# Software-pipelined start of the expert units: the first unit's gather, gate/up products and SiLU interleaved on the tensor and scalar engines, with the pair loops shifted by one unit

A Trainium2 kernel in raw Bass, reviewed for correctness before it was run.

## The reference

~~~python
import jax, jax.numpy as jnp
from jax import lax
import numpy as np
D_MODEL = 2048
BATCH = 1
SEQ = 512
DEPTH = 1
CONV_GROUPS = 8
CONV_WIDTH = D_MODEL // 2
CONV_K = 3
SGU_GROUPS = 8
SGU_WIDTH = D_MODEL // 2
SGU_GROUP_DIM = SGU_WIDTH // SGU_GROUPS
CHUNK = 128
N_BRANCH = 2
BRANCH_WIDTH = CONV_WIDTH
D_IN = 3 * CONV_WIDTH + 2 * SGU_WIDTH + N_BRANCH * D_MODEL
N_EXPERT_GROUPS = 4
EXPERTS_PER_GROUP = 8
N_EXPERTS = N_EXPERT_GROUPS * EXPERTS_PER_GROUP
TOP_K = 2
D_EXPERT = D_MODEL // 4
MOE_BLOCK = 128
EPS = 1e-6
kernel_name = "hybrid_conv_sgu_hmoe_block"
def rmsnorm(x, g):
    xf = x.astype(jnp.float32)
    y = xf * lax.rsqrt(jnp.mean(xf * xf, axis=-1, keepdims=True) + EPS)
    return (y * g.astype(jnp.float32)).astype(x.dtype)
def layernorm(x, g, b):
    xf = x.astype(jnp.float32)
    mu = jnp.mean(xf, axis=-1, keepdims=True)
    xc = xf - mu
    var = jnp.mean(xc * xc, axis=-1, keepdims=True)
    y = xc * lax.rsqrt(var + EPS)
    return (y * g.astype(jnp.float32) + b.astype(jnp.float32)).astype(x.dtype)
def hybrid_mixer(xn, w_in, b_gate, conv_w, ln_v_g, ln_v_b, sgu_w, sgu_b, w_branch, w_out):
    bsz, s, _ = xn.shape
    proj = xn @ w_in
    c_pre, b_post, xa, z, gates = jnp.split(
        proj, [CONV_WIDTH, 2 * CONV_WIDTH, 3 * CONV_WIDTH, 3 * CONV_WIDTH + 2 * SGU_WIDTH], axis=-1)
    xc = c_pre * xa
    xp = jnp.pad(xc, ((0, 0), (CONV_K - 1, 0), (0, 0)))
    conv = conv_w[0] * xp[:, 0:s]
    for k in range(1, CONV_K):
        conv = conv + conv_w[k] * xp[:, k:k + s]
    y_a = b_post * conv
    z = jax.nn.gelu(z)
    u, v = jnp.split(z, 2, axis=-1)
    v = layernorm(v, ln_v_g, ln_v_b)
    v = v.reshape(bsz, s // CHUNK, CHUNK, SGU_GROUPS, SGU_GROUP_DIM)
    causal = jnp.tril(jnp.ones((CHUNK, CHUNK), dtype=bool))
    ws = jnp.where(causal[None], sgu_w, jnp.zeros_like(sgu_w))
    mixed = jnp.einsum('gts,bnsgc->bntgc', ws, v) + sgu_b.T[:, :, None]
    y_b = u * mixed.reshape(bsz, s, SGU_WIDTH)
    branches = jnp.stack([y_a, y_b], axis=2)
    br = jnp.einsum('bsrw,rwd->bsrd', branches, w_branch)
    g = jax.nn.sigmoid(gates + b_gate).reshape(bsz, s, N_BRANCH, D_MODEL)
    merged = jnp.sum(g * br, axis=2)
    return merged @ w_out
def hier_moe(xn, router_g, router_g_b, router_e, router_e_b, w_gate, w_up, w_down):
    bsz, s, d = xn.shape
    n = bsz * s
    xt = xn.reshape(n, d)
    g_logits = (xt @ router_g + router_g_b).astype(jnp.float32)
    g_prob = jax.nn.softmax(g_logits, axis=-1)
    g_idx = jnp.argmax(g_logits, axis=-1)
    g_w = jnp.take_along_axis(g_prob, g_idx[:, None], axis=1)[:, 0]
    e_logits = (xt @ router_e + router_e_b).astype(jnp.float32).reshape(n, N_EXPERT_GROUPS, EXPERTS_PER_GROUP)
    e_sel = jnp.take_along_axis(e_logits, g_idx[:, None, None], axis=1)[:, 0]
    e_prob = jax.nn.softmax(e_sel, axis=-1)
    top_w, top_i = lax.top_k(e_prob, TOP_K)
    top_w = top_w / jnp.sum(top_w, axis=-1, keepdims=True)
    expert_id = (g_idx[:, None] * EXPERTS_PER_GROUP + top_i).astype(jnp.int32)
    weight = (g_w[:, None] * top_w).astype(xt.dtype)
    a = n * TOP_K
    flat_e = expert_id.reshape(a)
    flat_tok = jnp.repeat(jnp.arange(n, dtype=jnp.int32), TOP_K)
    flat_w = weight.reshape(a)
    order = jnp.argsort(flat_e)
    sorted_e = flat_e[order]
    counts = jnp.bincount(flat_e, length=N_EXPERTS).astype(jnp.int32)
    start = jnp.cumsum(counts) - counts
    padded = (counts + MOE_BLOCK - 1) // MOE_BLOCK * MOE_BLOCK
    pad_end = jnp.cumsum(padded)
    pad_start = pad_end - padded
    rank = jnp.arange(a, dtype=jnp.int32) - start[sorted_e]
    dest = pad_start[sorted_e] + rank
    p = -(-a // MOE_BLOCK) * MOE_BLOCK + N_EXPERTS * MOE_BLOCK
    buf_tok = jnp.zeros((p,), jnp.int32).at[dest].set(flat_tok[order])
    buf_w = jnp.zeros((p,), xt.dtype).at[dest].set(flat_w[order])
    n_blocks = p // MOE_BLOCK
    block_e = jnp.minimum(
        jnp.searchsorted(pad_end, jnp.arange(n_blocks, dtype=jnp.int32) * MOE_BLOCK, side='right'),
        N_EXPERTS - 1)
    xb = xt[buf_tok].reshape(n_blocks, MOE_BLOCK, d)
    def expert_block(args):
        xblk, e = args
        h = jax.nn.silu(xblk @ w_gate[e]) * (xblk @ w_up[e])
        return h @ w_down[e]
    yb = lax.map(expert_block, (xb, block_e))
    y = jax.ops.segment_sum(yb.reshape(p, d) * buf_w[:, None], buf_tok, num_segments=n)
    return y.reshape(bsz, s, d)
def setup_inputs(seed: int = 0) -> dict:
    key = jax.random.key(seed)
    ks = jax.random.split(key, 24)
    def nrm(k, shape, scale):
        return jax.random.normal(k, shape, jnp.float32) * scale
    d = D_MODEL
    return {
        "x": nrm(ks[0], (BATCH, SEQ, d), 1.0),
        "norm1_g": 1.0 + nrm(ks[1], (DEPTH, d), 0.02),
        "w_in": nrm(ks[2], (DEPTH, d, D_IN), d ** -0.5),
        "b_gate": nrm(ks[3], (DEPTH, N_BRANCH * d), 0.02),
        "conv_w": nrm(ks[4], (DEPTH, CONV_K, CONV_WIDTH), CONV_K ** -0.5),
        "ln_v_g": 1.0 + nrm(ks[5], (DEPTH, SGU_WIDTH), 0.02),
        "ln_v_b": nrm(ks[6], (DEPTH, SGU_WIDTH), 0.02),
        "sgu_w": nrm(ks[7], (DEPTH, SGU_GROUPS, CHUNK, CHUNK), CHUNK ** -0.5),
        "sgu_b": 1.0 + nrm(ks[8], (DEPTH, SGU_GROUPS, CHUNK), 0.02),
        "w_branch": nrm(ks[9], (DEPTH, N_BRANCH, BRANCH_WIDTH, d), BRANCH_WIDTH ** -0.5),
        "w_out": nrm(ks[10], (DEPTH, d, d), d ** -0.5),
        "norm2_g": 1.0 + nrm(ks[11], (DEPTH, d), 0.02),
        "router_g": nrm(ks[12], (DEPTH, d, N_EXPERT_GROUPS), d ** -0.5),
        "router_g_b": nrm(ks[13], (DEPTH, N_EXPERT_GROUPS), 0.01),
        "router_e": nrm(ks[14], (DEPTH, d, N_EXPERTS), d ** -0.5),
        "router_e_b": nrm(ks[15], (DEPTH, N_EXPERTS), 0.01),
        "w_gate": nrm(ks[16], (DEPTH, N_EXPERTS, d, D_EXPERT), d ** -0.5),
        "w_up": nrm(ks[17], (DEPTH, N_EXPERTS, d, D_EXPERT), d ** -0.5),
        "w_down": nrm(ks[18], (DEPTH, N_EXPERTS, D_EXPERT, d), D_EXPERT ** -0.5),
        "final_g": 1.0 + nrm(ks[19], (d,), 0.02),
    }
def reference(x, norm1_g, w_in, b_gate, conv_w, ln_v_g, ln_v_b, sgu_w, sgu_b, w_branch, w_out,
              norm2_g, router_g, router_g_b, router_e, router_e_b, w_gate, w_up, w_down, final_g):
    h = x
    for l in range(DEPTH):
        h = h + hybrid_mixer(rmsnorm(h, norm1_g[l]), w_in[l], b_gate[l], conv_w[l], ln_v_g[l], ln_v_b[l],
                             sgu_w[l], sgu_b[l], w_branch[l], w_out[l])
        h = h + hier_moe(rmsnorm(h, norm2_g[l]), router_g[l], router_g_b[l], router_e[l], router_e_b[l],
                         w_gate[l], w_up[l], w_down[l])
    return rmsnorm(h, final_g)
_drawn_inputs = setup_inputs
def setup_inputs(seed=0):
    import zlib
    import numpy as np
    out = dict(_drawn_inputs(seed))
    spreads = {}
    factors = {'b_gate': 3.573,
     'ln_v_g': 18.981,
     'ln_v_b': 21.524,
     'sgu_b': 14.431,
     'router_g_b': 17.749,
     'router_e_b': 22.021,
     'final_g': 8.479,
     'norm2_g': 4.738}
    for name, (base, spread) in spreads.items():
        noise = np.random.default_rng([zlib.crc32(name.encode()), seed]).standard_normal(out[name].shape)
        drawn = base * np.exp(spread * noise) if base else spread * noise
        out[name] = __import__('jax').numpy.asarray(drawn.astype(out[name].dtype))
    for name, factor in factors.items():
        out[name] = (out[name] * factor).astype(out[name].dtype)
    return out
~~~

## The kernel before

This version passed the check below.

Parts that the change does not touch are left out, as marked.

~~~python
from contextlib import ExitStack
import concourse.bass as bass
from concourse import mybir
P = 128
F32 = mybir.dt.float32
F32R = mybir.dt.float32r
BF16 = mybir.dt.bfloat16
I32 = mybir.dt.int32
ALU = mybir.AluOpType
ACT = mybir.ActivationFunctionType
AX = mybir.AxisListType.X
EPS = 1e-6
CB = 512
CK = 2
RAW_SLOTS = 4
SPLIT_SLOTS = 2
EK = 4
TILE = 32
CAP = 2 * TILE
MAX_OVER = 16
RING = 8
def hybrid_block(nc, x, norm1_g, mixer_w, b_gate, conv_w, ln_v_g, ln_v_b, sgu_w, sgu_b,
                 norm2_g, router_w, router_b, expert_w, final_g, consts, out):
    _, N, D = x.shape
    W = ln_v_g.shape[1]
    G = sgu_w.shape[1]
    KT, NT, WT = D // P, N // P, W // P
    KC, WC = KT // CK, WT // CK
    DB, WB = D // CB, W // CB
    MB = CB // P
    assert NT == 4 and MB == 4 and sgu_w.shape[2] == P
    EG = 4
    E = router_w.shape[2] - EG
    EPG = E // EG
    PAIRS = E // 2
    PER = P // E
    assert TILE + PER * P >= N and 2 * N // (CAP + 1) < MAX_OVER and 4 * TILE == P
    KX = D // (EK * P)
    DX = D // CB
    LX = 2 * KX + DX
    USED = LX
    assert 2 * LX % RING == 0 and EK * P == CB and MB == EK
    x_v = x[0].rearrange("(m p) d -> p m d", p=P)
    out_v = out[0].rearrange("(m p) d -> p m d", p=P)
    Q_V = 0
    Q_CONV = Q_V + WB * KC
    Q_U = Q_CONV + WB * 3 * KC
    Q_MERGE = Q_U + WB * KC
    Q_OUT = Q_MERGE + DB * 2 * (KC + WC)
    Q_END = Q_OUT + DB * KC
    with ExitStack() as ctx:
        def sb(name, shape, dt=F32):
            return ctx.enter_context(nc.sbuf_tensor(name, shape, dt))
        def sem(name):
            return ctx.enter_context(nc.semaphore(name))
        const = sb("const", [P, consts.shape[1]])
        ident = const[:, 0:P]
        place = [4 * P]
        def const_part(n):
            place[0] += n
            return const[:, place[0] - n:place[0]]
        iota_c, iota_u, desc_g, desc_e, key_row, key_col, cand_t = (
            const_part(n) for n in (E, MAX_OVER, EG, EPG, E, 1, 1))
        wide = const[:, P:4 * P]
        constb = sb("constb", [P, 3, P], BF16)
        before, ones, cand_e = (constb[:, k] for k in range(3))
        pos = sb("pos", [P, NT, E])
        w32 = sb("w32", [P, NT, E])
        pc, wc = sb("pc", [P, NT, 4]), sb("wc", [P, NT, 3])
        order, shared_e = sb("order", [1, E], I32), sb("shared_e", [1, PAIRS], I32)
        shared_b, shared_r = sb("shared_b", [1, PAIRS], I32), sb("shared_r", [P, PAIRS])
        wsl = sb("wsl", [P, 1])
        over_n, over_e = sb("over_n", [1, 1], I32), sb("over_e", [1, MAX_OVER], I32)
        over_r = sb("over_r", [P, MAX_OVER])
        bgate = sb("bgate", [P, 2 * KT])
        convw = sb("convw", [P, 3, WT])
        sumsq, sumsq2 = sb("sumsq", [P, NT]), sb("sumsq2", [P, NT])
        warm = sb("warm", [P, 4])
        rstd = sb("rstd", [P, NT])
        var = sb("var", [P, NT])
        rvar = sb("rvar", [P, NT])
        bnst = sb("bnst", [P, NT, 2, 6])
        bnag = sb("bnag", [P, NT, 2])
        BASE = 24544
        assert nc.sbuf_base <= BASE, nc.sbuf_base
        def at(name, shape, dt, kib):
            return nc.alloc_sbuf_tensor_at(name, shape, dt, offset=BASE + int(kib * 1024))
        xh, xl = at("xh", [P, KT, N], F32R, 0), at("xl", [P, KT, N], F32R, 32)
        mh, ml = at("mh", [P, KT, N], F32R, 0), at("ml", [P, KT, N], F32R, 32)
        yah, yal = at("yah", [P, WT, N], F32R, 64), at("yal", [P, WT, N], F32R, 80)
        ybh, ybl = at("ybh", [P, WT, N], F32R, 96), at("ybl", [P, WT, N], F32R, 112)
        xnat = at("xnat", [P, NT, D], F32, 64)
        g1bc = at("g1bc", [P, D], F32, 96)
        wsraw = at("wsraw", [P, G, P], F32, 104)
        cbuf = at("cbuf", [P, MB, N], F32, 96)
        xc = at("xc", [P, MB, N + 2], F32, 104)
        lng, lnb = at("lng", [P, W], F32, 116), at("lnb", [P, W], F32, 120)
# ... lines 98 to 106 left out
        sg = at("sg", [P, MB, N], F32, 192)
        ring = at("ring", [P, RING, EK, CB], F32, 96)
        xn = at("xn", [P, NT, D], F32, 160)
        g2bc = at("g2bc", [P, D], F32, 40)
# ... lines 111 to 113 left out
        hh, sl = at("hh", [P, CB], F32, 56), at("sl", [P, CB], F32, 58)
        ht = at("ht", [P, EK, P], F32, 60)
        selb = at("selb", [P, NT, P], BF16, 62)
        self_ = at("self_", [P, NT, P], F32, 160)
# ... lines 118 to 121 left out
        def rt(name, shape, dt=F32):
# ... lines 123 to 126 left out
            place[0] += (n + 31) // 32 * 32
            assert place[0] <= 200 * 1024 - 64
            return t
        rw = rt("rw", [P, KT, EG + E])
# ... lines 131 to 151 left out
        unit_ofb, full_ofb = rt("unit_ofb", [P, E], BF16), rt("full_ofb", [P, E], BF16)
        orderf, flags = rt("orderf", [P, PAIRS, 2]), rt("flags", [P, PAIRS])
        sharedf, notflag = rt("sharedf", [P, PAIRS]), rt("notflag", [P, PAIRS])
        unit_rb = rt("unit_rb", [P, MAX_OVER], BF16)
        over_nf = rt("over_nf", [P, 1])
        ps = ctx.enter_context(nc.psum_tensor("ps", [P, 8, CB], F32))
# ... lines 158 to 184 left out
        order_ready, order_done, pairs_ready = sem("order_ready"), sem("order_done"), sem("pairs_ready")
        ring_in = [sem(f"ring_in{s}") for s in range(RING)]
        sel_ready, gat_done, xg_done, seltr_done, selt_done = (
            sem(n) for n in ("sel_ready", "gat_done", "xg_done", "seltr_done", "selt_done"))
        used, silu_done, h_done, htr_done, ht_ready = (
            sem(n) for n in ("used", "silu_done", "h_done", "htr_done", "ht_ready"))
# ... lines 191 to 195 left out
        CREDITS = ((set_free[0], 1), (set_free[1], 1), (u_used, 1), (mrg_sum, 1), (sg_ready, 1), (h_ready[0], 1),
                   (h_ready[1], 1), (xg_done, 2), (y_split, 2), (add_done, NT), (cb_done, 5), (h_done, 1))
        block = ctx.enter_context(nc.Block())
        N_SMALL = 5
        @block.sync
        def _(sp):
# ... lines 202 to 228 left out
            for i in range(lead, tail):
                out_chunks(i)
                for c in (2 * (i - lead), 2 * (i - lead) + 1):
                    expert_chunk((c % 2) * LX + c // 2, c)
            with sp.Fori(tail, Q_END // RAW_SLOTS) as i:
                out_chunks(i)
            sp.wait_ge(pe_chunk, Q_END)
            sp.dma_start(g2bc[:], norm2_g.partition_broadcast(P).rearrange("p o d -> p (o d)")).then_inc(g2_in, 16)
            def unit_chunks(u, first, last, expert):
                for c in range(first, last):
                    sp.wait_ge(used, u * USED + (c // 2 - RING // 2 + 1))
                    expert_chunk(expert(c % 2) * LX + c // 2, c % RING)
            def experts(u):
                return [sp.value_load(order[0:1, bass.ds(u * 2 + ab, 1)], min_val=0, max_val=E - 1) for ab in range(2)]
            sp.wait_ge(pairs_ready, 1)
            with sp.Fori(0, PAIRS - 1) as u:
                e = experts(u)
                unit_chunks(u, RING, 2 * LX, lambda ab: e[ab])
                e = experts(u + 1)
                unit_chunks(u + 1, 0, RING, lambda ab: e[ab])
            e = [sp.value_load(order[0:1, E - 2 + ab:E - 1 + ab], min_val=0, max_val=E - 1) for ab in range(2)]
            for c in range(RING, 2 * LX):
                sp.wait_ge(used, (PAIRS - 1) * USED + c // 2 - RING // 2 + 1)
                expert_chunk(e[c % 2] * LX + c // 2, c % RING)
            sp.wait_ge(sel_ready, 1)
            sp.dma_start(fgbc[:], final_g.partition_broadcast(P).rearrange("p o d -> p (o d)")).then_inc(fg_in, 16)
            sp.wait_ge(table_ready, 1)
            n_over = sp.value_load(over_n[0:1, 0:1], min_val=0, max_val=MAX_OVER - 1)
            with sp.If(n_over > 0):
                with sp.Fori(0, MAX_OVER - 1) as i:
                    with sp.If(i < n_over):
                        e = sp.value_load(over_e[0:1, bass.ds(i, 1)], min_val=0, max_val=E - 1)
                        for l in range(LX):
                            sp.wait_ge(used, (i + PAIRS) * USED + (l - RING // 2 + 1))
                            expert_chunk(e * LX + l, 2 * l % RING)
            for m in range(NT):
                sp.wait_ge(out_ready, m + 1)
# ... lines 266 to 288 left out
        def _(act):
# ... lines 290 to 302 left out
            def turned(m):
                for kc in range(KT // 4):
                    t = m * (KT // 4) + kc
                    act.wait_ge(tr_done, t + 1)
                    nc.scalar.activation(xh[:, 4 * kc:4 * kc + 4, m * P:(m + 1) * P],
                                         ps[:, 4 + t % 4].rearrange("p (k n) -> p k n", k=4), ACT.Copy).then_inc(tr_hi, 1)
            def hi(q, c):
# ... lines 310 to 366 left out
                    for m in range(MB):
                        nc.scalar.activation(sg[:, m], ps[:, m], ACT.Sigmoid,
                                             bias=bgate[:, bass.ds(i * MB + r * KT + m, 1)]).then_inc(sg_ready, 1)
                    for c in range(WC):
                        hi_at(i, Q_MERGE, 2 * (KC + WC), q + KC + 2 + c)
            with act.Fori(0, DB - 1) as i:
                for c in range(KC):
                    hi_at(i, Q_OUT, KC, 2 + c)
            for c in range(2, KC):
                hi(Q_OUT + (DB - 1) * KC, c)
            act.wait_ge(m_ready, KT)
            act.dma_start(rw[:], router_w).then_inc(router_in, 16)
            act.dma_start(rb[:], router_b.partition_broadcast(P).rearrange("p o d -> p (o d)")).then_inc(router_in, 16)
            preload(ACT.Sqrt, 2)
            for m in range(NT):
                act.wait_ge(h_ready[1], NT * (DB // 2 - 1) + 1)
                act.wait_ge(h_ready[0], NT * (DB // 2) + 1)
                square(m, h[:, m, 0:D - CB], sumsq, NT + m + 1)
            for m in range(NT):
                act.wait_ge(h_ready[1], NT * (DB // 2 - 1) + m + 2)
                square(m, h[:, m, D - CB:D], sumsq2, 2 * NT + m + 1)
            root(slice(0, NT), NT + 2)
            for m in range(NT):
                for kc in range(KT // 4):
                    t = m * (KT // 4) + kc
                    act.wait_ge(xt_done, t + 1)
                    if m >= 2:
                        act.wait_ge(logit_done, m - 1)
                    nc.scalar.activation(xt[:, m % 2, 4 * kc:4 * kc + 4], ps[:, 4 + t % 4].rearrange("p (k n) -> p k n", k=4),
                                         ACT.Copy).then_inc(xt_ready, 1)
                nc.scalar.activation(xb[:, 0, m], xn[:, m], ACT.Copy).then_inc(xb0_ready, 1)
            preload(ACT.Exp, 3)
            act.wait_ge(gsh_ready, 1)
            nc.scalar.activation(gexp[:], gsh[:], ACT.Exp).then_inc(gexp_ready, 1)
            act.wait_ge(esh_ready, 1)
            nc.scalar.activation(eexp[:], esh[:], ACT.Exp).then_inc(eexp_ready, 1)
            act.wait_ge(xr_last, 1)
            nc.scalar.activation(xb[:, 1, NT - 1], xn[:, NT - 1], ACT.Copy).then_inc(xb1_last, 1)
            def gathered(u, p):
                for kc in range(KT // 4):
                    act.wait_ge(gat_done, u * (KT // 4) + (kc + 1))
                    nc.scalar.activation(xg[p][:, 4 * kc:4 * kc + 4], ps[:, 6 + kc % 2].rearrange("p (k n) -> p k n", k=4),
                                         ACT.Copy).then_inc(xg_done, 1)
            def silu(u):
                act.wait_ge(used, u * USED + (2 * KX - 1))
                act.wait_ge(h_done, u + 1)
                nc.scalar.activation(sl[:], ps[:, 0], ACT.Silu).then_inc(silu_done, 1)
            def high_y(u):
                for c in range(DX):
                    act.wait_ge(used, u * USED + (2 * KX + c + 1))
                    act.wait_ge(cb_done, u * 4 * NT + (NT * c - NT + 5 if c else 1))
                    nc.scalar.activation(yh[:, c % 2], ps[:, 2 + c % 2], ACT.Copy).then_inc(yh_done, 1)
            def first_products(u):
                act.wait_ge(used, u * USED + 1)
            gathered(0, 0)
            with act.Fori(0, PAIRS // 2 - 1) as w:
                for p in range(2):
                    u = w * 2 + p
                    first_products(u)
                    gathered(u + 1, 1 - p)
                    silu(u)
                    high_y(u)
            first_products(PAIRS - 2)
            gathered(PAIRS - 1, 1)
            silu(PAIRS - 2)
            high_y(PAIRS - 2)
            silu(PAIRS - 1)
            high_y(PAIRS - 1)
            act.wait_ge(table_ready, 1)
            n_over = act.value_load(over_n[0:1, 0:1], min_val=0, max_val=MAX_OVER - 1)
            with act.If(n_over > 0):
                with act.Fori(0, MAX_OVER - 1) as i:
                    with act.If(i < n_over):
                        gathered(i + PAIRS, 0)
                        silu(i + PAIRS)
                        high_y(i + PAIRS)
            act.wait_ge(moe_done, 1)
            for m in range(NT):
                square(m, h[:, m], sumsq, 3 * NT + m + 1)
                if m % 2 == 1:
                    root(slice(m - 1, m + 1), NT + 2 + (m + 1) // 2)
        @block.tensor
        def _(pe):
            pe.wait_ge(const_in, 16)
            for t in range(NT * KT // 4):
                m, kc = t // (KT // 4), t % (KT // 4)
                pe.wait_ge(xn_ready, m + 1)
                if t >= 4:
                    pe.wait_ge(tr_lo, t - 3)
                for j in range(4):
                    k = 4 * kc + j
                    last = nc.tensor.transpose(ps[:, 4 + t % 4, j * P:(j + 1) * P], xnat[:, m, k * P:(k + 1) * P], ident)
                last.then_inc(tr_done, 1)
            pe.wait_ge(ws_masked, 1)
            pe.wait_ge(sq_done, NT)
            for g in range(G):
                last = nc.tensor.transpose(ps[:, g // 4, (g % 4) * P:(g % 4 + 1) * P], wsraw[:, g], ident)
            last.then_inc(wst_tr, 1)
            pe.wait_ge(wst_ready, 1)
            pe.wait_ge(tr_lo, NT * KT // 4)
            def channel_block(ah, al, kts, base, q):
                for c in range(kts // CK):
                    pe.wait_ge(lo_done, q + c + 1)
                    for j in range(CK):
                        k = c * CK + j
                        for m in range(MB):
                            o = ps[:, base + m]
                            whi = wh[:, c % SPLIT_SLOTS, j, m * P:(m + 1) * P]
                            wlo = wl[:, c % SPLIT_SLOTS, j, m * P:(m + 1) * P]
                            nc.tensor.matmul(o, whi, ah[:, k], start=(k == 0), stop=False)
                            nc.tensor.matmul(o, whi, al[:, k], start=False, stop=False)
                            last = nc.tensor.matmul(o, wlo, ah[:, k], start=False, stop=(k == kts - 1))
                    last.then_inc(pe_chunk, 1)
            def token_block(ah, al, base, q, ready=None):
                for c in range(KC):
                    pe.wait_ge(lo_done, q + c + 1)
                    for j in range(CK):
                        k = c * CK + j
                        if ready is not None:
                            pe.wait_ge(ready, k + 1)
                        for m in range(NT):
# ... lines 488 to 505 left out
            for i in range(WB):
                pe.wait_ge(v_ready, NT)
                pe.wait_ge(set_free[1], WB + i + 1)
                for m in range(MB):
                    g = i * MB + m
                    for n in range(NT):
                        last = nc.tensor.matmul(ps[:, 4 + m, n * P:(n + 1) * P], v[:, n, g * P:(g + 1) * P],
                                                wst[:, g], start=True, stop=True)
                last.then_inc(mixed_done, 1)
                if i == 0:
# ... lines 516 to 536 left out
            for m in range(NT):
                for kc in range(KT // 4):
                    t = m * (KT // 4) + kc
                    pe.wait_ge(xn2_ready, m + 1)
                    if t >= 4:
# ... lines 542 to 544 left out
                    for j in range(4):
                        k = 4 * kc + j
                        last = nc.tensor.transpose(ps[:, 4 + t % 4, j * P:(j + 1) * P], xn[:, m, k * P:(k + 1) * P], ident)
                    last.then_inc(xt_done, 1)
# ... lines 549 to 558 left out
            for n in range(NT):
                for b in range(n + 1):
                    nc.tensor.matmul(ps[:, 4, n * E:(n + 1) * E], before if b == n else ones, m32b[:, b],
                                     start=(b == 0), stop=(b == n))
            nc.tensor.matmul(ps[:, 5, 0:1], m128[:].rearrange("p e t -> p (e t)"), ones[:, 0:1], start=True, stop=True)
            nc.tensor.matmul(ps[:, 6, 0:E], ones, msumb[:], start=True, stop=True).then_inc(rank_done, 1)
            pe.wait_ge(order_ready, 1)
            nc.tensor.matmul(ps[:, 7, 0:E], cand_e, unit_ofb[:], start=True, stop=True)
            nc.tensor.matmul(ps[:, 7, E:2 * E], ones, full_ofb[:], start=True, stop=True).then_inc(order_done, 1)
            def further_units():
                pe.wait_ge(active_ready, 1)
                nc.tensor.matmul(ps[:, 5, 2:3], before, activeb[:], start=True, stop=True).then_inc(prefix_done, 1)
                pe.wait_ge(unit_ready, 1)
                for k, (t, what) in enumerate(((cand_e, unit_ohb), (ones, unit_rb), (ones, unit_ohb))):
                    last = nc.tensor.matmul(ps[:, 4, k * MAX_OVER:(k + 1) * MAX_OVER], t, what[:], start=True, stop=True)
                last.then_inc(table_done, 1)
                pe.wait_ge(table_ready, 1)
            SHARED, SECOND, FIRST = slice(0, TILE), slice(TILE, 2 * TILE), slice(CAP, 2 * CAP)
            def pair_product(bank, lhs, l, j, s, first, end):
                a = 2 * l % RING
                for tile, w in ((FIRST, ring[:, a, j]), (SHARED, ring[:, bass.ds(s + a, 1), j].rearrange("p o n -> p (o n)")),
                                (SECOND, ring[:, a + 1, j])):
                    last = nc.tensor.matmul(ps[tile, bank], lhs[:, tile], w, start=first, stop=end, skip_group_check=True)
                return last
            def gather(u, first, last_kc):
                for kc in range(first, last_kc):
                    pe.wait_ge(sel_ready, u + 1)
                    pe.wait_ge(xg_done, u * (KT // 4) + (kc + 1))
                    for j in range(4):
                        k = 4 * kc + j
                        for n in range(NT):
                            for b in range(3):
                                last = nc.tensor.matmul(ps[:, 6 + kc % 2, j * P:(j + 1) * P], xb[:, b, n, k * P:(k + 1) * P],
                                                        selb[:, n], start=(n == 0 and b == 0), stop=(n == NT - 1 and b == 2))
                    last.then_inc(gat_done, 1)
            def added(u):
                pe.wait_ge(add_done, u * (DX * NT) + NT)
            def turn_selection(u):
                added(u)
                pe.wait_ge(xg_done, (u + 1) * (KT // 4) + 2)
                for n in range(NT):
                    nc.tensor.transpose(ps[:, 6, n * P:(n + 1) * P], self_[:, n], ident)
# ... lines 601 to 603 left out
            def landed(u, c):
                pe.wait_ge(ring_in[c % RING], u * (2 * LX // RING * 16) + (c // RING + 1) * 16)
            def gate_up(u, p, l, s=None):
                landed(u, 2 * l)
                if s is not None:
                    landed(u, 2 * l + 1)
                kc = l // 2
                for j in range(EK):
                    first, end = kc == 0 and j == 0, kc == KX - 1 and j == EK - 1
                    if s is not None:
                        last = pair_product(l % 2, xg[p][:, EK * kc + j], l, j, s, first, end)
                    else:
                        last = nc.tensor.matmul(ps[:, l % 2], xg[p][:, EK * kc + j], ring[:, 2 * l % RING, j],
                                                start=first, stop=end)
                last.then_inc(used, 1)
            def turn_hidden(u):
                pe.wait_ge(h_done, u + 2)
                for j in range(EK):
                    last = nc.tensor.transpose(ps[:, 0, j * P:(j + 1) * P], hh[:, j * P:(j + 1) * P], ident)
                last.then_inc(htr_done, 1)
                pe.wait_ge(ht_ready, u + 1)
            def down(u, c, s=None):
                l = 2 * KX + c
                landed(u, 2 * l)
                if s is not None:
                    landed(u, 2 * l + 1)
                pe.wait_ge(y_split, u * DX + (c + 1))
                for j in range(EK):
                    if s is not None:
                        last = pair_product(2 + c % 2, ht[:, j], l, j, s, j == 0, j == EK - 1)
                    else:
                        last = nc.tensor.matmul(ps[:, 2 + c % 2], ht[:, j], ring[:, 2 * l % RING, j],
                                                start=(j == 0), stop=(j == EK - 1))
                last.then_inc(used, 1)
            def combine(u, c):
                pe.wait_ge(y_split, u * DX + (c + 3))
                for n in range(NT):
                    pe.wait_ge(add_done, u * (DX * NT) + (c * NT + n + 1))
                    nc.tensor.matmul(ps[:, 4 + n], selt[:, n], yh[:, c % 2], start=True, stop=False)
                    nc.tensor.matmul(ps[:, 4 + n], selt[:, n], yl[:, c % 2], start=False, stop=True).then_inc(cb_done, 1)
            def back(u, gathered, s=None):
                pe.wait_ge(selt_done, u + 1)
                down(u, 0, s)
                pe.wait_ge(xg_done, gathered * (KT // 4) + 2)
                for c in range(1, DX):
                    down(u, c, s)
                    combine(u, c - 1)
                combine(u, DX - 1)
            def pair_unit(u, p, more):
                s = pe.value_load(shared_b[0:1, bass.ds(u, 1)], min_val=0, max_val=1)
                gate_up(u, p, 0, s)
                turn_selection(u)
                gate_up(u, p, 1, s)
                for l in range(2, 2 * KX):
                    gate_up(u, p, l, s)
                    if more and l < 2 + KT // 4:
                        pe.wait_ge(selt_done, u + 1)
                        gather(u + 1, l - 2, l - 1)
                turn_hidden(u)
                back(u, u + 2 if more else u + 1, s)
            pe.wait_ge(xb0_ready, NT)
            pe.wait_ge(xb1_ready, NT - 1)
            pe.wait_ge(xb1_last, 1)
            pe.wait_ge(xb2_ready, NT)
            gather(0, 0, KT // 4)
            further_units()
            with pe.Fori(0, PAIRS // 2 - 1) as w:
                for p in range(2):
                    pair_unit(w * 2 + p, p, more=True)
            pair_unit(PAIRS - 2, 0, more=True)
            pair_unit(PAIRS - 1, 1, more=False)
            n_over = pe.value_load(over_n[0:1, 0:1], min_val=0, max_val=MAX_OVER - 1)
            with pe.If(n_over > 0):
                with pe.Fori(0, MAX_OVER - 1) as i:
                    with pe.If(i < n_over):
                        u = i + PAIRS
                        added(u)
                        gather(u, 0, KT // 4)
                        turn_selection(u)
                        for l in range(2 * KX):
                            gate_up(u, 0, l)
                        turn_hidden(u)
                        back(u, u + 1)
        @block.vector
        def _(dve):
            for s, credit in CREDITS:
                dve.sem_inc(s, credit)
            nc.vector.memset(warm[:], 1.0).then_inc(warm_ready, 1)
            step = [0]
            def link(ins):
                step[0] += 1
                ins.then_inc(dve_step, 1)
                dve.wait_ge(dve_step, step[0])
            def finish_root(m, n, link=link):
                nc.vector.reciprocal(rvar[:, m], var[:, m]).then_inc(rvar_ready, 1)
                dve.wait_ge(root_done, n)
                link(nc.vector.tensor_tensor(rvar[:, m], rstd[:, m], rstd[:, m], ALU.mult))
                link(nc.vector.tensor_tensor(rvar[:, m], rvar[:, m], var[:, m], ALU.mult))
                link(nc.vector.tensor_scalar(rvar[:, m], rvar[:, m], -0.5, 1.5, ALU.mult, ALU.add))
                link(nc.vector.tensor_tensor(rstd[:, m], rstd[:, m], rvar[:, m], ALU.mult))
            def norm(m, squares_done, n, link=link):
                dve.wait_ge(sq_done, squares_done)
                link(nc.vector.tensor_scalar(var[:, m], sumsq[:, m], 1.0 / D, EPS, ALU.mult, ALU.add))
                finish_root(m, n, link)
            def turned_low(m):
                for kc in range(KT // 4):
                    t = m * (KT // 4) + kc
                    dve.wait_ge(tr_hi, t + 1)
                    dst = slice(4 * kc, 4 * kc + 4), slice(m * P, (m + 1) * P)
                    nc.vector.tensor_tensor(xl[:, dst[0], dst[1]], ps[:, 4 + t % 4].rearrange("p (k n) -> p k n", k=4),
                                            xh[:, dst[0], dst[1]].bitcast(F32), ALU.subtract).then_inc(tr_lo, 1)
            dve.wait_ge(const_in, 16)
            nc.vector.tensor_copy(constb[:].rearrange("p a b -> p (a b)"), wide).then_inc(constb_ready, 1)
            for m in range(NT):
                norm(slice(m, m + 1), m + 1, m + 1)
                dve.wait_ge(g1_in, 16)
                nc.vector.scalar_tensor_tensor(out=xnat[:, m], in0=xnat[:, m], scalar=rstd[:, m:m + 1], in1=g1bc[:],
                                               op0=ALU.mult, op1=ALU.mult).then_inc(xn_ready, 1)
                if m >= 1:
                    turned_low(m - 1)
            turned_low(NT - 1)
            dve.wait_ge(wst_tr, 1)
            nc.vector.tensor_copy(wst[:].rearrange("p g t -> p (g t)"), ps[:, 0:2].rearrange("p a b -> p (a b)")
                                  ).then_inc(wst_ready, 1)
            for m in range(NT):
# ... lines 729 to 748 left out
            CONV_STEPS = 4
# ... lines 750 to 783 left out
            SGU_STEPS = 1
# ... lines 785 to 902 left out
            link(nc.vector.tensor_reduce(rank[:], ahead[:], AX, ALU.add))
            nc.vector.tensor_scalar(is_first[:], rank[:], PAIRS - 0.5, None, ALU.is_lt)
            nc.vector.tensor_scalar(spot[:], rank[:], -2.0, 2.0 * E - 1, ALU.mult, ALU.add)
            link(nc.vector.tensor_scalar(spot2[:], rank[:], 4.0, 1.0 - 2 * E, ALU.mult, ALU.add))
# ... lines 907 to 921 left out
            link(nc.vector.tensor_tensor(sharedf[:].unsqueeze(2), sharedf[:].unsqueeze(2), orderf[:, :, 1:2], ALU.add))
            nc.vector.tensor_copy(shared_b[:], notflag[0:1])
            nc.vector.tensor_copy(shared_e[:], sharedf[0:1]).then_inc(pairs_ready, 1)
            dve.wait_ge(pairs_ready, 1)
# ... lines 926 to 930 left out
            SEL_STEPS = 2
            def select_pair(u, chain):
                first, second = (dve.value_load(order[0:1, bass.ds(u * 2 + ab, 1)], min_val=0, max_val=E - 1)
                                 for ab in range(2))
                shared = dve.value_load(shared_e[0:1, bass.ds(u, 1)], min_val=0, max_val=E - 1)
                nc.vector.tensor_scalar(pc[:, :, 0:1], pos[:, :, bass.ds(shared, 1)], shared_r[:, bass.ds(u, 1)], None, ALU.subtract)
                nc.vector.tensor_copy(pc[:, :, 1:2], pos[:, :, bass.ds(second, 1)])
# ... lines 938 to 945 left out
            link(nc.vector.tensor_tensor(by_unit[:].rearrange("p (u b) -> p u b", b=2),
                                         unit_of[:].rearrange("p (u b) -> p u b", b=2),
                                         flags[:].unsqueeze(2).to_broadcast([P, PAIRS, 2]), ALU.mult))
            nc.vector.tensor_scalar(spot[:], is_first[:], 2.0 * TILE, -float(TILE), ALU.mult, ALU.add)
            link(nc.vector.tensor_reduce(own_flag[:], by_unit[:], AX, ALU.add))
# ... lines 951 to 965 left out
            def take_selection(u):
# ... lines 967 to 969 left out
                nc.vector.tensor_copy(wsl[TILE:CAP], ps[TILE:CAP, 7, 1:2])
                nc.vector.tensor_copy(wsl[CAP:], ps[CAP:, 7, 2:3]).then_inc(selt_done, 1)
            def hidden(u):
                dve.wait_ge(silu_done, u + 1)
                dve.wait_ge(used, u * USED + 2 * KX)
                dve.wait_ge(selt_done, u + 1)
                nc.vector.scalar_tensor_tensor(out=hh[:], in0=ps[:, 1], scalar=wsl[:], in1=sl[:], op0=ALU.mult,
                                               op1=ALU.mult).then_inc(h_done, 1)
# ... lines 978 to 984 left out
            def add(u, c):
                for n in range(NT):
                    dve.wait_ge(cb_done, u * (DX * NT) + (c * NT + n + 6))
                    hs = h[:, n, c * CB:(c + 1) * CB]
                    nc.vector.tensor_tensor(hs, hs, ps[:, 4 + n], ALU.add).then_inc(add_done, 1)
            def back(u):
                hidden(u)
                take_hidden(u)
# ... lines 993 to 996 left out
                add(u, DX - 1)
            with dve.Fori(0, PAIRS - 1) as u:
                take_selection(u)
                select_pair(u + 1, chain_in(u, SEL_STEPS, step[0]))
                back(u)
            step[0] += (PAIRS - 1) * SEL_STEPS
            def select_over(i, chain):
                e = dve.value_load(over_e[0:1, bass.ds(i, 1)], min_val=0, max_val=E - 1)
                for k in range(3):
                    nc.vector.tensor_copy(wc[:, :, k:k + 1], w32[:, :, bass.ds(e, 1)])
# ... lines 1007 to 1010 left out
                select(chain)
            take_selection(PAIRS - 1)
            select_over(0, link)
            back(PAIRS - 1)
            n_over = dve.value_load(over_n[0:1, 0:1], min_val=0, max_val=MAX_OVER - 1)
            OVER_STEPS = 3
            with dve.If(n_over > 0):
                with dve.Fori(0, MAX_OVER - 1) as i:
                    with dve.If(i < n_over):
                        u = i + PAIRS
                        take_selection(u)
                        select_over(i + 1, chain_in(i, OVER_STEPS, step[0]))
                        back(u)
            dve.wait_ge(add_done, n_over * (DX * NT) + (PAIRS * DX * NT + NT))
            nc.vector.memset(prefix[:], 0.0).then_inc(moe_done, 1)
            step_end = sem("step_end")
# ... lines 1027 to 1037 left out
def mixer_stream(w_in, w_branch, w_out):
    import numpy as np
    D, W = w_in.shape[0], w_branch.shape[1]
# ... lines 1041 to 1060 left out
def expert_stream(w_gate, w_up, w_down):
    import numpy as np
    E, D, F = w_gate.shape
    KC, DC = D // (EK * P), D // CB
    stream = np.empty((E, 2 * KC + DC, P, EK, CB), w_gate.dtype)
    stream[:, 0:2 * KC:2] = w_gate.reshape(E, KC, EK, P, F).transpose(0, 1, 3, 2, 4)
    stream[:, 1:2 * KC:2] = w_up.reshape(E, KC, EK, P, F).transpose(0, 1, 3, 2, 4)
    stream[:, 2 * KC:] = w_down.reshape(E, EK, P, DC, CB).transpose(0, 3, 2, 1, 4)
    return stream.reshape(E * (2 * KC + DC), P, EK * CB)
def shape_constants(EG, E):
    import numpy as np
# ... lines 1072 to 1075 left out
    parts = [np.eye(P), c[:, None] < c[None, :], np.ones((P, P)),
             np.repeat(c[:, None] // per, P, axis=1),
             np.tile(np.arange(E), (P, 1)), np.tile(np.arange(MAX_OVER), (P, 1)),
             np.tile(np.arange(EG, 0, -1), (P, 1)), np.tile(np.arange(E // EG, 0, -1), (P, 1)),
             np.tile(key, (P, 1)), key[c // per][:, None],
             CAP + P * (c[:, None] % per)]
    return np.concatenate(parts, axis=1).astype(np.float32)
def kernel(x, norm1_g, w_in, b_gate, conv_w, ln_v_g, ln_v_b, sgu_w, sgu_b, w_branch, w_out,
# ... lines 1084 to 1087 left out
    from concourse.bass_utils import run_bass_kernel_spmd as _run
    assert w_in.shape[0] == 1
    D = x.shape[2]
    laid = {
# ... lines 1092 to 1106 left out
    for name, a in laid.items():
        a = _np.ascontiguousarray(a)
        arrays[f"in_{name}_dram"] = a
        args.append(nc.dram_tensor(f"in_{name}_dram", a.shape, _mybir.dt.from_np(a.dtype), kind="ExternalInput").ap())
    args.append(nc.dram_tensor("out_0_dram", x.shape, _mybir.dt.from_np(_np.dtype('float32')), kind="ExternalOutput").ap())
# ... lines 1112 to 1115 left out
~~~

## The change

The first expert unit used to wait for its whole token gather and for the overflow table before any expert product could start. The new prologue gathers unit 0 one 512-column slice at a time and runs the two gate/up products that need that slice as soon as ScalarE has copied it out. The overflow-table matmuls move behind the first slice, where they fill a gap. Unit 1 is gathered before unit 0's hidden layer is turned, and the steady loops then cover units 1 to 14 with the buffer parity adjusted.

~~~diff
--- before.py
+++ after.py
@@ -38,9 +38,9 @@
     KX = D // (EK * P)
     DX = D // CB
     LX = 2 * KX + DX
     USED = LX
-    assert 2 * LX % RING == 0 and EK * P == CB and MB == EK
+    assert 2 * LX % RING == 0 and PAIRS % 2 == 0 and KX == KT // 4 and EK * P == CB and MB == EK
     x_v = x[0].rearrange("(m p) d -> p m d", p=P)
     out_v = out[0].rearrange("(m p) d -> p m d", p=P)
     Q_V = 0
     Q_CONV = Q_V + WB * KC
@@ -418,19 +418,18 @@
                     nc.scalar.activation(yh[:, c % 2], ps[:, 2 + c % 2], ACT.Copy).then_inc(yh_done, 1)
             def first_products(u):
                 act.wait_ge(used, u * USED + 1)
             gathered(0, 0)
+            silu(0)
+            gathered(1, 1)
+            high_y(0)
             with act.Fori(0, PAIRS // 2 - 1) as w:
-                for p in range(2):
-                    u = w * 2 + p
+                for q in (1, 2):
+                    u = w * 2 + q
                     first_products(u)
-                    gathered(u + 1, 1 - p)
+                    gathered(u + 1, 1 - q % 2)
                     silu(u)
                     high_y(u)
-            first_products(PAIRS - 2)
-            gathered(PAIRS - 1, 1)
-            silu(PAIRS - 2)
-            high_y(PAIRS - 2)
             silu(PAIRS - 1)
             high_y(PAIRS - 1)
             act.wait_ge(table_ready, 1)
             n_over = act.value_load(over_n[0:1, 0:1], min_val=0, max_val=MAX_OVER - 1)
@@ -664,14 +663,25 @@
             pe.wait_ge(xb0_ready, NT)
             pe.wait_ge(xb1_ready, NT - 1)
             pe.wait_ge(xb1_last, 1)
             pe.wait_ge(xb2_ready, NT)
-            gather(0, 0, KT // 4)
-            further_units()
+            s0 = pe.value_load(shared_b[0:1, 0:1], min_val=0, max_val=1)
+            for kc in range(KX):
+                gather(0, kc, kc + 1)
+                pe.wait_ge(xg_done, kc + 3)
+                if kc == KX - 1:
+                    turn_selection(0)
+                for l in (2 * kc, 2 * kc + 1):
+                    gate_up(0, 0, l, s0)
+                if kc == 0:
+                    further_units()
+            pe.wait_ge(selt_done, 1)
+            gather(1, 0, KT // 4)
+            turn_hidden(0)
+            back(0, 2, s0)
             with pe.Fori(0, PAIRS // 2 - 1) as w:
-                for p in range(2):
-                    pair_unit(w * 2 + p, p, more=True)
-            pair_unit(PAIRS - 2, 0, more=True)
+                for q in (1, 2):
+                    pair_unit(w * 2 + q, q % 2, more=True)
             pair_unit(PAIRS - 1, 1, more=False)
             n_over = pe.value_load(over_n[0:1, 0:1], min_val=0, max_val=MAX_OVER - 1)
             with pe.If(n_over > 0):
                 with pe.Fori(0, MAX_OVER - 1) as i:
~~~

## The check

The check is the build for the chip, then a run in the instruction-level simulator with its race detector on. The run must end, and the outputs must be finite and agree with the reference within bounds. The ways it can end:

A. it passes
B. a data race: two accesses to the same memory (SBUF, PSUM or DRAM) that nothing orders, a PSUM bank conflict among them
C. a semaphore race: a wait that different increments can meet, or an increment or clear that is not ordered with a wait and can change what the wait sees
D. deadlock or hang: instructions wait on each other for ever, whether the build finds the cycle, the simulator stops, or the run times out
E. NaN or inf turns up in an output or on the way
F. wrong values: finite, but they differ from the reference by more than the check allows
G. a read of memory that was never written or still holds another tile's data, or an access out of bounds
H. the build refuses the kernel: no space, an operand or instruction that the hardware rules do not allow, or a check of the builder such as low-precision accumulation
I. the chip stops the program with an error

## The review, before the run

Sizes: KT=16, KX=4, DX=4, LX=USED=12, RING=8, PAIRS=16, NT=4. Both new asserts hold (16 is even, 4 == 4).

**Slice pipeline on PE and ACT.** `xg_done` starts with credit 2. After `gather(0, kc, kc+1)`, PE waits for `kc + 3`, which is the credit plus ACT's copies 0..kc. ACT cannot copy slice kc+1 before PE gathers it, so only those increments can meet the wait. `gate_up(0, 0, l)` for l = 2kc, 2kc+1 reads `xg[0][:, 4*kc+j]`, which is that slice. Safe.

**Banks 6 and 7.**
- `turn_selection(0)` waits `xg_done >= 6`, so all four copies are out. `add_done >= 4` is met by credit.
- It comes after the last `gather(0)`, so rewriting `selb` behind it stays ordered.
- `gather(1)` follows `pe.wait_ge(selt_done, 1)`, so DVE has read banks 6 and 7. Its own waits are 5, 6, 7 and 8.

**Banks 0, 1, 4 and 5.** The first two products now precede `further_units`, but they write only banks 0 and 1. The table work uses banks 4 and 5 behind `active_ready` and `unit_ready`. `gather(0, 0, 1)` has already waited for `sel_ready`.

**Deadlock.**
- `silu(0)` needs `used >= 7` and `h_done >= 1` (credit). PE reaches l=6 without needing `gathered(1)`.
- `gather(1)` slice 2 needs `xg_done >= 7`, which ACT supplies after `silu(0)`.
- `turn_hidden(0)` needs `h_done >= 2`. DVE reaches that through `take_selection(0)` and `select_pair(1)`.
- `back(0, 2, s0)` needs `xg_done >= 10`, which is 2 + 8. ACT runs `gathered(1, 1)` before `high_y(0)`.
- SP's chunk 8 needs `used >= 1`, and it does not wait for the table before that. No cycle found.

**Loops.** Seven trips with q in (1, 2) give units 1..14. PE uses `xg[q % 2]`, and ACT fills `1 - q % 2` with unit u+1. Unit 15 uses `xg[1]`. `gathered(1, 1)` no longer has `first_products`, but `silu(0)` imposes the stronger `used >= 7`. Increment totals per unit are unchanged.

**Register load of the pair flag, the least trusted place.** `s0 = pe.value_load(shared_b[0:1, 0:1], ...)` now stands before the first `gather`.
- DVE writes it with `nc.vector.tensor_copy(shared_b[:], notflag[0:1])`. The flags come from the order matmuls, whose completion PE signals with `order_done`.
- PE's earlier wait on `order_ready` therefore precedes that write and cannot order it.
- `pairs_ready` follows the write. SP and DVE wait on it, but no PE wait on it is shown.
- Before the change, `pair_unit` loaded `shared_b` after `gather` (`sel_ready`) and `further_units` (`table_ready`), both of which DVE signals later. The new load has neither in front of it.
- Between the order matmuls and the load stand only `xb0_ready`, `xb1_ready`, `xb1_last` and `xb2_ready`. ACT produces the first and third. The others belong to the residual split of `xn`, most plausibly at least in part GpSimd work in the omitted lines. None appears to depend on DVE having passed the `shared_b` copy.

The engines run independent streams, as the Trainium skill's architecture page states, so this read has no order against the write.

Timing decides the symptom. GpSimd needs about 4.5 µs per two-input pass over 2048 columns (the Trainium skill's GPSIMD reference). The residual split then probably ends after DVE's small routing operations, so the value would be present and the race detector would object. If the split ends earlier, PE reads a never-written int32.

The load would be safe only if one of the xb increments that PE waits for is ordered after the `shared_b` copy, for instance on an omitted DVE line after `pairs_ready`. The code goes straight on to selection there, which makes that unlikely. Placing the load after `gather(0, 0, 1)`, or adding a `pairs_ready` wait, would close it.

**Numerics.** The accumulation order within each bank is the same, and `first`/`end` are still set at l=0,1 and l=6,7. No change.

A 0.27, B 0.53, C 0.02, D 0.04, E 0.01, F 0.02, G 0.09, H 0.01, I 0.01

Forecast: B.

## The result

The version read memory that it had not written, or went out of bounds.

~~~text
RuntimeError: Attempt to read data for sbuf tensor shared_b (id: 14) accessed memory that's uninitialized
~~~

## The repair

A later version passed the same check. Against the failing version:

~~~diff
--- before.py
+++ after.py
@@ -658,18 +658,19 @@
                     if more and l < 2 + KT // 4:
                         pe.wait_ge(selt_done, u + 1)
                         gather(u + 1, l - 2, l - 1)
                 turn_hidden(u)
                 back(u, u + 2 if more else u + 1, s)
             pe.wait_ge(xb0_ready, NT)
             pe.wait_ge(xb1_ready, NT - 1)
             pe.wait_ge(xb1_last, 1)
             pe.wait_ge(xb2_ready, NT)
+            pe.wait_ge(pairs_ready, 1)
             s0 = pe.value_load(shared_b[0:1, 0:1], min_val=0, max_val=1)
             for kc in range(KX):
                 gather(0, kc, kc + 1)
                 pe.wait_ge(xg_done, kc + 3)
                 if kc == KX - 1:
                     turn_selection(0)
                 for l in (2 * kc, 2 * kc + 1):
                     gate_up(0, 0, l, s0)
                 if kc == 0:
~~~

## Why

**The fault.** The change moved a register load ahead of everything that had ordered it. In the tensor engine's new prologue, `s0 = pe.value_load(shared_b[0:1, 0:1], min_val=0, max_val=1)` stands directly after the four waits on `xb0_ready`, `xb1_ready`, `xb1_last` and `xb2_ready`. Those semaphores report that the copies of the token data in `xb` are ready. `shared_b` is something else: a routing result, whose only write shown is VectorE's `nc.vector.tensor_copy(shared_b[:], notflag[0:1])`.

**The order of events.**
- PE runs the order matmuls, the second of which signals `order_done`, and goes on in its own stream to the `xb` waits.
- The vector engine finishes its ordering work on those results. It builds the flags, copies `notflag` into `shared_b`, copies `sharedf` into `shared_e`, and with that last copy raises `pairs_ready`.
- Nothing in the shown code makes PE wait for that tail. Its earlier `pe.wait_ge(order_ready, 1)` comes before the matmuls that feed it.

In the run the `xb` waits were met before the copy into `shared_b`, and PE read the tensor before that write. Hence the message: `sbuf tensor shared_b` was `uninitialized`. An index out of bounds is not the cause, because the slice `[0:1, 0:1]` lies inside the `[1, PAIRS]` tensor.

**Why the earlier version passed.** There the load was the first line of `pair_unit`, after `gather(0, 0, KT // 4)` and `further_units()`. The gather waits for `sel_ready` and `further_units` for `table_ready`. The selection code stands after `pairs_ready` in VectorE's code, and the overflow work most likely does too; the increments themselves are in omitted lines. So the load was ordered by waits that had been put there for other data. The loads in the shifted loops still come after those waits and were not the problem.

**The repair.** One line is added: `pe.wait_ge(pairs_ready, 1)`, immediately before the load. The increment hangs on the copy into `shared_e`, which follows the copy into `shared_b` on the same engine. The two copies touch different tensors, and VectorE's queue is in order. This is a cure and not a silencing: it supplies the missing edge from writer to reader, as SP already did with `sp.wait_ge(pairs_ready, 1)` before its loads of `order`.

It closed no cycle, since the repaired version ran to its end. VectorE presumably waits for `order_done` on its way to `pairs_ready` (that wait is in omitted lines), and PE signals `order_done` earlier in its code than the new wait. No clear of `pairs_ready` is shown, so one more waiter at 1 takes nothing from the others.

The sliced gather, the `kc + 3` waits, the position of `further_units()`, the ScalarE reordering, the parity with q in (1, 2) and the new asserts are the same in the failing and the passing version. They have nothing to do with the fault, and the passing run supports them.

Placing the load after the first `gather(0, kc, kc + 1)`, behind its `sel_ready` wait, should also work if `sel_ready` is raised after the copy into `shared_b`, as the order of VectorE's code suggests (not run).

**Not settled.** The run does not show which of the four `xb` waits was met last, or how far PE was ahead of VectorE. Nor does it show whether the race detector would have objected had the read come later.

## On a chip

It could do harm on a chip: PE and VectorE run independent streams joined only by semaphores (the Trainium skill, "Trainium Architecture — The Big Picture"), so PE may load whatever bytes `shared_b` holds before the copy. By the code, `s0` picks the ring slot in `ring[:, bass.ds(s + a, 1), j]` for unit 0's shared tile, so a wrong 0 or 1 multiplies those rows by the other expert's weights, and a larger stale value could address past the intended slots. Whether PE gets there first on a chip was not run.

## The review in hindsight

The review named the cause exactly: the new load of `shared_b`, unordered against VectorE's copy, with `pairs_ready` as the missing wait. It then chose B and gave G only 0.09.

The step that went wrong was "The residual split then probably ends after DVE's small routing operations, so the value would be present". One GpSimd pass was priced and set against a VectorE chain whose length was not estimated. It was also not asked when the split starts.

The shown code points the other way. The `xb` copies are made from `xn`, and ScalarE makes its `xb[:, 0, m]` inside the transpose loop, without waiting for the last router logits. Of the copies shown, `xb[:, 1, NT - 1]` alone stands behind both softmax exponentials in ScalarE's code. The routing still needs round trips through PE for `rank_done` and `order_done`, with `link` waiting after many of the operations. VectorE's last stretch to `shared_b` presumably cannot begin until the order matmuls complete (the wait is in omitted lines), and PE stands just before its load at that point. Data upstream of a long dependent chain is likely to be ready first.

A second clue was that `shared_b` has a tensor of its own and one shown write. A read that comes too early therefore finds never-written bytes, which the simulator refuses at the read itself. That should have put G well above 0.09.

## What to carry to other kernels

When a change moves a read to an earlier place, list every wait it used to stand behind and ask which of them ordered its operand, even if each was written for other data. A register load must be ordered after its writer like any other cross-engine read, and here `pairs_ready`, raised after that write, already existed. For memory that is written only once, a missing order can show up as a read of unwritten bytes rather than as a race, so compare what each side still has to wait for before choosing between the two.
